# A change to a kernel

A Trainium2 kernel in Tile. Each change is traced through the code before it is run; then its result is given, and at the end why.

## The inputs

From the reference program:

~~~python
D_MODEL = 1024
BATCH = 1
SEQ = 256
DEPTH = 2
GRID_W = 64
CTX_LEN = 256
EPS = 1e-6
CONV_CH = 512
CONV_WIDTH = 31
N_HEADS = 8
HEAD_DIM = 64
V_DIM = 2 * HEAD_DIM
QK_W = N_HEADS * 2 * HEAD_DIM
ATTN_W = N_HEADS * V_DIM
Q_BLOCK = 128
ROPE_BASE = 10000.0
POOL_CH = 512
POOL_WINDOWS = (2, 4, 8, 16)
POOL_GROUP = POOL_CH // len(POOL_WINDOWS)
N_BRANCH = 3
D_FF = -(-(8 * D_MODEL) // (3 * 256)) * 256
N_MOD = 6
COL_A = 0
COL_Q = COL_A + 2 * CONV_CH
COL_K = COL_Q + QK_W
COL_V = COL_K + QK_W
COL_P = COL_V + ATTN_W
COL_G = COL_P + POOL_CH
IN_W = COL_G + N_BRANCH * D_MODEL
kernel_name = "hybrid_conv_diffattn_pool_dit_block"
_drawn_inputs = setup_inputs
def setup_inputs(seed: int = 0) -> dict:
    key = jax.random.key(seed)
    ks = jax.random.split(key, 32)
    f32 = jnp.float32
    nrm = lambda k, shape, s: jax.random.normal(k, shape, f32) * s
    gain = lambda k, shape: 1.0 + 0.02 * jax.random.normal(k, shape, f32)
    L = DEPTH
    return {
        "x": nrm(ks[0], (BATCH, SEQ, D_MODEL), 1.0),
        "c": nrm(ks[1], (BATCH, D_MODEL), 1.0),
        "ctx": nrm(ks[2], (BATCH, CTX_LEN, D_MODEL), 1.0),
        "c_ctx": nrm(ks[3], (D_MODEL,), 1.0),
        "w_mod": nrm(ks[4], (L, D_MODEL, N_MOD * D_MODEL), 0.5 * D_MODEL ** -0.5),
        "b_mod": nrm(ks[5], (L, N_MOD * D_MODEL), 0.02),
        "g_pre_mix": gain(ks[6], (L, D_MODEL)),
        "g_post_mix": gain(ks[7], (L, D_MODEL)),
        "w_in": nrm(ks[8], (L, D_MODEL, IN_W), D_MODEL ** -0.5),
        "b_gate": nrm(ks[9], (L, N_BRANCH * D_MODEL), 0.02),
        "conv_w": nrm(ks[10], (L, CONV_WIDTH, CONV_CH), CONV_WIDTH ** -0.5),
        "conv_b": nrm(ks[11], (L, CONV_CH), 0.02),
        "conv_ln_g": gain(ks[12], (L, CONV_CH)),
        "conv_ln_b": nrm(ks[13], (L, CONV_CH), 0.02),
        "w_conv_out": nrm(ks[14], (L, CONV_CH, D_MODEL), CONV_CH ** -0.5),
        "lam_q1": nrm(ks[15], (L, HEAD_DIM), 0.1),
        "lam_k1": nrm(ks[16], (L, HEAD_DIM), 0.1),
        "lam_q2": nrm(ks[17], (L, HEAD_DIM), 0.1),
        "lam_k2": nrm(ks[18], (L, HEAD_DIM), 0.1),
        "subln_g": gain(ks[19], (L, V_DIM)),
        "w_attn_out": nrm(ks[20], (L, ATTN_W, D_MODEL), ATTN_W ** -0.5),
        "w_pool_group": nrm(ks[21], (L, len(POOL_WINDOWS), POOL_GROUP, POOL_GROUP), POOL_GROUP ** -0.5),
        "pool_scale": 1.0 + 0.1 * jax.random.normal(ks[22], (L, POOL_CH), f32),
        "w_pool_out": nrm(ks[23], (L, POOL_CH, D_MODEL), POOL_CH ** -0.5),
        "w_out": nrm(ks[24], (L, D_MODEL, D_MODEL), D_MODEL ** -0.5),
        "g_pre_ffn": gain(ks[25], (L, D_MODEL)),
        "g_post_ffn": gain(ks[26], (L, D_MODEL)),
        "w_ffn_in": nrm(ks[27], (L, D_MODEL, 2 * D_FF), D_MODEL ** -0.5),
        "w_ffn_out": nrm(ks[28], (L, D_FF, D_MODEL), D_FF ** -0.5),
    }
def setup_inputs(seed=0):
    import zlib
    import numpy as np
    out = dict(_drawn_inputs(seed))
    spreads = {}
    factors = {'g_pre_mix': 5.967,
     'g_post_mix': 6.734,
     'b_gate': 8.0,
     'conv_b': 7.842,
     'conv_ln_g': 8.0,
     'conv_ln_b': 8.0,
     'lam_q1': 6.421,
     'lam_k1': 7.343,
     'lam_q2': 6.376,
     'lam_k2': 5.691,
     'subln_g': 8.0,
     'g_pre_ffn': 4.916,
     'g_post_ffn': 7.072}
    for name, (base, spread) in spreads.items():
        noise = np.random.default_rng([zlib.crc32(name.encode()), seed]).standard_normal(out[name].shape)
        drawn = base * np.exp(spread * noise) if base else spread * noise
        out[name] = __import__('jax').numpy.asarray(drawn.astype(out[name].dtype))
    for name, factor in factors.items():
        out[name] = (out[name] * factor).astype(out[name].dtype)
    return out
~~~

## The kernel

This version passes the check below. Parts that the changes do not touch are left out, as marked.

~~~python
import math
from collections import deque
from contextlib import ExitStack
import numpy as np
import concourse.bass as bass
import concourse.bacc as bacc
import concourse.tile as tile
from concourse import mybir
from concourse.bass_utils import run_bass_kernel_spmd
F32 = mybir.dt.float32
F32R = mybir.dt.float32r
AF = mybir.ActivationFunctionType
ALU = mybir.AluOpType
AX = mybir.AxisListType
PSUM = bass.MemoryType.PSUM
P = 128
D = 1024
KC = D // P
SEQ = 256
CTX = 256
NT = SEQ + CTX
DEPTH = 2
EPS = 1e-6
CONV_CH = 512
NCC = CONV_CH // P
CONV_W = 31
NH = 8
HD = 64
GRID_W = 64
# ... lines 30 to 38 left out
UW = 1024
O_BM = 0
O_GM = 48
O_GF = 56
O_BG = 64
O_CW = 88
O_CB = O_CW + NCC * CONV_W
O_LG = O_CB + 4
O_LB = O_LG + 4
O_SG = O_LB + 4
O_PS = O_SG + 1
NS = O_PS + 4
C_ID = 0
C_COS = 128
C_SIN = C_COS + SEQ
C_SEL = C_SIN + SEQ
C_OH = C_SEL + 2
C_ONE = C_OH + 63
C_EDGE = C_ONE + 1
NCONST = C_EDGE + 64
# ... lines 59 to 71 stand in the diff
        for name, gofs in (("po", 2 * D), ("co", 0)):
            for n in range(KC):
                order.append(("in", l, COL_G + gofs + n * P))
                if n % 2 == 0:
                    order.append((name, l, n // 2))
        for hf in range(2):
            order += [("wo", l, hf, kp) for kp in range(4)]
        for i in range(NFF):
            order += [("fi", l, i * P), ("fi", l, DFF + i * P)]
        for hf in range(2):
            order += [("fo", l, hf, kp) for kp in range(NFF // 2)]
    return order
def lay_unit(key, w):
    kind, l = key[0], key[1]
    if kind in ("in", "fi", "ao"):
        m = w[{"in": "w_in", "fi": "w_ffn_in", "ao": "w_attn_out"}[kind]][l]
        c = key[2] * P if kind == "ao" else key[2]
        return m[:, c:c + P].reshape(KC, P, P).transpose(1, 0, 2).reshape(P, UW)
    if kind in ("po", "co"):
        m = w[{"po": "w_pool_out", "co": "w_conv_out"}[kind]][l]
# ... lines 92 to 98 left out
    hf, kp = key[2], key[3]
# ... lines 100 to 107 left out
def lay_consts():
# ... lines 109 to 111 left out
    row = (tok // GRID_W).astype(np.float32)
    col = (tok % GRID_W).astype(np.float32)
    half = HD // 2
# ... lines 115 to 131 left out
def lay_params(w):
    prm = np.zeros((DEPTH, P, NS), np.float32)
# ... lines 134 to 143 left out
    prm[:, :, O_LG:O_LG + 4] = cm(w["conv_ln_g"], 4)
    prm[:, :, O_LB:O_LB + 4] = cm(w["conv_ln_b"], 4)
    prm[:, :, O_SG] = w["subln_g"]
    prm[:, :, O_PS:O_PS + 4] = cm(w["pool_scale"], 4)
    return prm
def lay_mod(w):
    m = w["w_mod"].reshape(DEPTH, 2, 4, P, 24, 256)
    return np.ascontiguousarray(m.transpose(0, 4, 1, 3, 2, 5)).reshape(
        DEPTH * 48, P, UW)
class Net:
    def __init__(self, ctx, tc, io):
        self.tc, self.nc, self.io = tc, tc.nc, io
        self.sb = ctx.enter_context(tc.tile_pool(name="sb", bufs=1))
        self.pp = ctx.enter_context(tc.tile_pool(name="pp", bufs=1, space=PSUM))
        self.dr = ctx.enter_context(tc.tile_pool(name="dr", bufs=1,
                                                 space=bass.MemoryType.DRAM))
        self.order = weight_order()
        self.prepped = deque()
        self.ui = 0
# ... lines 163 to 170 stand in the diff
        return self.sb.tile(shape, dt, tag=tag, name=f"{tag}{self.k}",
# ... lines 172 to 181 stand in the diff
    def prep(self):
        nc = self.nc
        key = self.order[self.pi]
        n = 512 if key[0] == "grp" else UW
        raw = self.t("raw", [P, UW])
        nc.sync.dma_start(out=raw[:, :n], in_=self.io["w"][self.pi, :, :n])
        hi = self.t("hi", [P, UW], F32R)
        lo = self.t("lo", [P, UW], F32R)
        nc.scalar.activation(hi[:, :n], raw[:, :n], AF.Copy)
        nc.vector.tensor_tensor(out=lo[:, :n], in0=raw[:, :n],
                                in1=hi[:, :n].bitcast(F32), op=ALU.subtract)
        self.prepped.append((key, hi, lo))
        self.pi += 1
    def unit(self, *key):
        while self.pi < len(self.order) and self.pi <= self.ui + self.AHEAD:
            self.prep()
        k, hi, lo = self.prepped.popleft()
        assert k == key, (k, key)
        self.ui += 1
        return hi, lo
    def step(self, n):
        while n > 0 and self.bg:
            self.bg.popleft()()
            n -= 1
    def drain(self):
        self.step(len(self.bg))
    def mm3(self, out, s, m, start, stop):
        (sh, sl), (mh, ml) = s, m
        mm = self.nc.tensor.matmul
        mm(out, sh, mh, start=start, stop=False)
        mm(out, sh, ml, start=False, stop=False)
        mm(out, sl, mh, start=False, stop=stop)
    def gemm_cm(self, out, u, acts, t0, t1, base=0):
        hi, lo = u
        n = len(acts)
        for k in range(n):
            c = slice((base + k) * P, (base + k + 1) * P)
            ah, al = acts[k]
            self.mm3(out, (hi[:, c], lo[:, c]), (ah[:, t0:t1], al[:, t0:t1]),
                     k == 0, k == n - 1)
    def split(self, hi, lo, src, lo_eng=None):
# ... lines 223 to 241 stand in the diff
            col = slice(part * 256, part * 256 + 256)
            for v in range(2 if l < DEPTH - 1 else 1):
                G = self.G[l, j, v]
                nc.tensor.matmul(ps[:, 256:512],
                                 self.sel[:, v:v + 1].to_broadcast([P, P]), rows,
                                 start=True, stop=True)
                rb = self.t("row", [P, 512])
                post = "g_post_mix" if j == 2 else "g_post_ffn"
                nc.sync.dma_start(
                    out=rb[:, 0:256],
                    in_=self.io["b_mod"][l:l + 1, j * D + col.start:j * D + col.stop]
                    .to_broadcast([P, 256]))
                nc.sync.dma_start(out=rb[:, 256:512],
                                  in_=self.io[post][l:l + 1, col].to_broadcast([P, 256]))
                nc.vector.tensor_tensor(out=G[:, col], in0=ps[:, 256:512],
                                        in1=rb[:, 0:256], op=ALU.add)
                nc.vector.tensor_tensor(out=G[:, col], in0=G[:, col], in1=rb[:, 256:512],
                                        op=ALU.mult)
            return
# ... lines 261 to 281 stand in the diff
            self.modv[l, j] = self.sb.tile([P, KC, 2], F32, tag=f"modv{j}",
                                           name=f"modv{l}_{j}", bufs=2)
    def new_G(self, l, j):
        for v in range(2 if l < DEPTH - 1 else 1):
            self.G[l, j, v] = self.t("G", [P, D])
    def load_params(self, l):
        nc = self.nc
        prm = self.sb.tile([P, NS], F32, tag="prm", name=f"prm{l}", bufs=2)
        nc.sync.dma_start(out=prm, in_=self.io["prm"][l])
        self.prm[l] = prm
    def rstd(self, ss, n, bias=None):
        r = self.st()
        self.nc.scalar.activation(r, ss, AF.Sqrt, scale=1.0 / n,
                                  bias=self.eps if bias is None else bias)
        self.nc.vector.reciprocal(out=r, in_=r)
        return r
    def stats(self, x, junk):
        nc = self.nc
        ss = self.st(2)
# ... lines 301 to 305 left out
    def affine_half(self, l, js, jc, H, tt, xs, i):
        nc = self.nc
        v = 0 if tt < 2 else 1
        S, sh = self.modv[l, jc], self.modv[l, js]
# ... lines 310 to 313 left out
        for c in range(4):
            kc = 4 * i + c
# ... lines 316 to 319 left out
            else:
                nc.scalar.activation(xs[i][:, sl], pt[:, sl], AF.Identity,
                                     scale=S[:, kc, v:v + 1], bias=sh[:, kc, v:v + 1])
        hi = H[0][i][:, :, tt * P:(tt + 1) * P]
        lo = H[1][i][:, :, tt * P:(tt + 1) * P]
        src = xs[i].rearrange("p (c t) -> p c t", c=4)
        self.split(hi, lo, src)
    def new_H(self):
        H = ([self.t("H", [P, 4, 512], F32R) for _ in range(2)],
             [self.t("H", [P, 4, 512], F32R) for _ in range(2)])
        acts = [(H[0][k // 4][:, k % 4, :], H[1][k // 4][:, k % 4, :])
                for k in range(KC)]
        return H, acts
    def norm_to_h(self, l, js, jc, H, tt, x, xs):
        nc = self.nc
        r = self.stats(x, xs)
        for i in range(2):
            nc.vector.tensor_scalar(xs[i], x[i], r, None, op0=ALU.mult)
        for i in range(2):
            self.affine_half(l, js, jc, H, tt, xs, i)
    def residual(self, l, jg, tt, y0, ss0, ps1, x, t1):
        nc = self.nc
        G = self.G[l, jg, 0 if tt < 2 else 1]
# ... lines 343 to 358 stand in the diff
        return y0, ss
    def out_proj(self, l, kind, nkp, acts, ntt, x, jg, tail, last):
        def mm(ps, u, kp, tt):
            hi, lo = u
            for kk in range(2):
                ah, al = acts[2 * kp + kk]
                c = slice(kk * 512, kk * 512 + 512)
                ts = slice(tt * P, (tt + 1) * P)
# ... lines 367 to 380 stand in the diff
            for tt in range(ntt):
                mm(pss[tt], u, kp, tt)
            self.step(1)
        us = [(kp, self.unit(kind, l, 1, kp)) for kp in range(nkp - last, nkp)]
        groups = [[tt] for tt in range(min(2, ntt))] + ([[2, 3]] if ntt > 2 else [])
        for grp in groups:
            for kp, u in us:
# ... lines 388 to 394 stand in the diff
    def rope_split(self, ps, scale, n):
        nc = self.nc
        q = self.c2("T")
        nc.scalar.activation(q[:, :n], ps[:, :n], AF.Copy, scale=scale)
        sh = self.t("sh", [P, SEQ])
        nc.vector.stream_shuffle(sh, q[:, 0:SEQ], [(i + 16) % 32 for i in range(32)])
        nc.vector.tensor_tensor(out=q[:, 0:SEQ], in0=q[:, 0:SEQ], in1=self.cos,
                                op=ALU.mult)
        nc.gpsimd.tensor_tensor(out=sh, in0=sh, in1=self.sin, op=ALU.mult)
        nc.vector.tensor_tensor(out=q[:, 0:SEQ], in0=q[:, 0:SEQ], in1=sh, op=ALU.add)
        hi, lo = self.c2("Q", F32R), self.c2("Q", F32R)
        self.split(hi[:, :n], lo[:, :n], q[:, :n])
        return hi, lo
    def lam_of(self, l):
        nc = self.nc
        lam_init = 0.8 - 0.6 * math.exp(-0.3 * l)
        lv = self.t("row", [P, 512])[:, 0:256]
        nc.sync.dma_start(out=lv, in_=self.io["lam"][l:l + 1, :].to_broadcast([P, 256]))
        v = lv.rearrange("p (a b d) -> p a b d", a=2, b=2)
        nc.vector.tensor_tensor(out=v[:, :, 0, :], in0=v[:, :, 0, :], in1=v[:, :, 1, :],
                                op=ALU.mult)
        s = self.st(2)
        nc.vector.tensor_reduce(out=s, in_=v[:, :, 0, :], axis=AX.X, op=ALU.add)
        nc.scalar.activation(s, s, AF.Exp)
        lam = self.sb.tile([P, 1], F32, tag="lam", name=f"lam{l}", bufs=2)
        nc.vector.tensor_tensor(out=lam, in0=s[:, 0:1], in1=s[:, 1:2], op=ALU.subtract)
        nc.vector.tensor_scalar(lam, lam, lam_init, None, op0=ALU.add)
        sg = self.sb.tile([P, 1], F32, tag="sg", name=f"sg{l}", bufs=2)
        nc.vector.tensor_scalar(sg, self.prm[l][:, O_SG:O_SG + 1], 1.0 - lam_init, None,
                                op0=ALU.mult)
# ... lines 425 to 431 stand in the diff
                ah, al = acts[2 * kp + kk]
                ts, c = slice(tt * P, (tt + 1) * P), slice(kk * 512, kk * 512 + 512)
                self.mm3(pss[tt], (ah[:, ts], al[:, ts]), (hi[:, c], lo[:, c]),
                         kp == 0 and kk == 0, kp == 3 and kk == 1)
        if first is not None:
            for kp in range(4):
                first(kp)
                u = self.unit("v", l, hf, kp)
                for tt in range(4):
                    mm(kp, u, tt)
        else:
            us = [self.unit("v", l, hf, kp) for kp in range(4)]
            for grp in ([0], [1], [2, 3]):
                for kp in range(4):
                    for tt in grp:
                        mm(kp, us[kp], tt)
        out = []
        for tt in range(4):
            hi, lo = self.c2("V", F32R), self.c2("V", F32R)
# ... lines 451 to 453 left out
    def scores(self, q, k, qt, k0, lam):
        nc = self.nc
        n = NT - k0
        es = []
        ss = self.st(2)
        mx = self.st(2)
        pss = [self.ps("s") for _ in range(2)]
        for a, b in ((0, 0), (0, 1), (1, 0)):
            for j in range(2):
                rp = slice(64 * j, 64 * j + 64)
                nc.tensor.matmul(pss[j][:, :n], q[a][rp, qt * P:(qt + 1) * P],
                                 k[b][rp, k0:NT], start=(a == 0 and b == 0),
                                 stop=(a == 1))
        for j in range(2):
            nc.vector.tensor_reduce(out=mx[:, j:j + 1], in_=pss[j][:, :n], axis=AX.X,
                                    op=ALU.max, negate=True)
            e = self.c2("E")
            nc.scalar.activation(e[:, :n], pss[j][:, :n], AF.Exp, bias=mx[:, j:j + 1],
                                 accum_out=ss[:, j:j + 1])
            es.append(e)
# ... lines 474 to 488 stand in the diff
            a = [self.scores(q, k, 2 * grp + i, k0, lam) for i in range(2)]
            nk = (NT - k0) // P
            for pr in range(nk // 2):
                pt = self.ps("t")
                for c in range(2):
                    for i in range(2):
                        nc.tensor.transpose(
                            pt[:, c * 256 + i * P:c * 256 + (i + 1) * P],
                            a[i][:, (2 * pr + c) * P:(2 * pr + c + 1) * P], self.ident)
                hi, lo = self.c2("A", F32R), self.c2("A", F32R)
                self.split(hi, lo, pt)
                for c in range(2):
                    kc = 2 * pr + c
                    vh, vl = V[k0 // P + kc]
                    s = slice(c * 256, c * 256 + 256)
# ... lines 504 to 521 stand in the diff
        for h in range(NH):
            bc = self.ps("t")
            nc.tensor.matmul(bc[:, :n], self.ident[0:NH, h:h + 1].to_broadcast([NH, P]),
                             rs[0:NH, :n], start=True, stop=True)
            nc.vector.scalar_tensor_tensor(out=os[h][:, :n], in0=os[h][:, :n], scalar=sg,
                                           in1=bc[:, :n], op0=ALU.mult, op1=ALU.mult)
            hi, lo = self.c2("V", F32R), self.c2("V", F32R)
# ... lines 529 to 534 stand in the diff
        n = nseq * SEQ
# ... lines 536 to 542 stand in the diff
                                        prm[:, O_CB + i:O_CB + i + 1], op0=ALU.mult,
                                        op1=ALU.add)
            return f
        def tap(i, d):
            def f():
                s = d - CONV_W // 2
                a, b = max(0, -s), min(SEQ, SEQ - s)
                w = O_CW + i * CONV_W + d
                av = accs[i][:, :n].rearrange("p (q t) -> p q t", q=nseq)[:, :, a:b]
                uv = us[i][:, :n].rearrange("p (q t) -> p q t", q=nseq)[:, :, a + s:b + s]
                nc.vector.scalar_tensor_tensor(out=av, in0=uv, scalar=prm[:, w:w + 1],
# ... lines 554 to 566 stand in the diff
            mu = total(accs)
            sq = []
# ... lines 569 to 582 stand in the diff
            for i in range(NCC):
                nc.vector.tensor_tensor(out=accs[i][:, :n], in0=accs[i][:, :n],
                                        in1=s2[:, :n], op=ALU.mult)
            for i in range(NCC):
                nc.scalar.activation(accs[i][:, :n], accs[i][:, :n], AF.Silu,
                                     scale=prm[:, O_LG + i:O_LG + i + 1],
                                     bias=prm[:, O_LB + i:O_LB + i + 1])
            for i in range(NCC):
                hi, lo = self.c2("E", F32R), self.c2("Q", F32R)
                self.split(hi[:, :n], lo[:, :n], accs[i][:, :n])
                out.append((hi[:, :n], lo[:, :n]))
        tasks = []
# ... lines 595 to 609 stand in the diff
            nc.gpsimd.memset(a[:, 8 + SEQ:W], 0.0)
            nc.scalar.activation(a[:, 8:8 + SEQ], p[:, s * SEQ:(s + 1) * SEQ], AF.Copy)
            src, n, d = a, W, 1
            for i in range(g + 1):
                dst = b0 if i % 2 == 0 else b1
                n -= d
                nc.gpsimd.tensor_tensor(out=dst[:, :n], in0=src[:, 0:n],
                                        in1=src[:, d:d + n], op=ALU.add)
                src, d = dst, d * 2
            o = 8 - w // 2
            sv = src[:, o:o + SEQ]
            ov = out[:, s * SEQ:(s + 1) * SEQ]
            nc.gpsimd.tensor_scalar(ov, sv, 1.0 / w, None, op0=ALU.mult)
            def edge(v):
                return bass.AP(v.tensor, v.offset, [v.ap[0], [SEQ - 8, 2], [1, 8]])
            nc.gpsimd.tensor_tensor(
                out=edge(ov), in0=edge(sv),
                in1=self.edges[:, g * 16:g * 16 + 16].rearrange("p (a b) -> p a b", a=2),
                op=ALU.mult)
            nc.gpsimd.tensor_tensor(out=ov, in0=ov, in1=a[:, 8:8 + SEQ], op=ALU.subtract)
        n = nseq * SEQ
        hi, lo = self.c2("E", F32R), self.c2("E", F32R)
        self.split(hi[:, :n], lo[:, :n], out[:, :n])
        return hi, lo
    def layer(self, l, H, acts, first, xin, xnext, tail):
        nc = self.nc
        need_ctx = l < DEPTH - 1
        nseq = 2 if need_ctx else 1
# ... lines 638 to 644 stand in the diff
        self.new_G(l, 2)
        fill = deque(range(8, 12))
        for h in range(NH):
            if h == 4:
                V1 = self.v_proj(l, 1, acts)
            qk = []
            for col, sc, m in ((COL_Q, HD ** -0.5, n), (COL_K, 1.0, NT)):
                u = self.unit("in", l, col + h * P)
# ... lines 653 to 700 stand in the diff
            else:
                m = ms[n_]
                nc.vector.tensor_tensor(out=gs[:, :n], in0=py[:, :n], in1=gs[:, :n],
                                        op=ALU.mult)
                nc.gpsimd.tensor_tensor(out=m[:, :n], in0=m[:, :n], in1=gs[:, :n],
                                        op=ALU.add)
            if branch == 0:
                hi, lo = self.c2("V", F32R), self.c2("V", F32R)
                self.split(hi[:, :n], lo[:, :n], m[:, :n])
                mhl.append((hi[:, :n], lo[:, :n]))
        for n_ in range(KC):
            merge(1, n_, yb, ("ao", l, n_), 0)
            self.step(6)
        hi, lo = self.unit("grp", l)
        yc = []
        for g in range(4):
            ps = self.ps("g")
            c = slice(g * P, (g + 1) * P)
# ... lines 719 to 721 left out
            nc.scalar.activation(z[:, :n], ps[:, :n], AF.Copy,
                                 scale=prm[:, O_PS + g:O_PS + g + 1])
# ... lines 724 to 726 left out
        for n_ in range(KC):
# ... lines 728 to 730 left out
        self.drain()
        x = self.load_x(xin, ntt, "Q")
        self.new_modv_fill(l)
        for n_ in range(KC):
# ... lines 735 to 738 left out
            if n_ >= 4 and self.fill:
                self.fill.popleft()()
        while self.fill:
            self.fill.popleft()()
        H2, acts2 = self.new_H()
        xs_d = self.dr.tile([ntt, P, D], F32, name=f"xs{l}_0", tag=f"xs{l}_0")
# ... lines 745 to 748 left out
        self.out_proj(l, "wo", 4, mhl, ntt, x, 2, mid, 4 if need_ctx else 2)
        tags = ["V"] * 16 + ["O"] * 8 + ["Q"] * 8 + ["E"] * 6 + ["A"] * 6
        self.new_G(l, 5)
        fill = deque((l, b) for b in range(20, 24))
        if l + 1 < DEPTH:
            self.load_params(l + 1)
            self.new_modv(l + 1)
            for part in range(4):
                fill.append((l + 1, part))
# ... lines 758 to 764 stand in the diff
            hi, lo = self.c2(tags[2 * i], F32R), self.c2(tags[2 * i + 1], F32R)
            self.split(hi[:, :n], lo[:, :n], s[:, :n])
            fa.append((hi[:, :n], lo[:, :n]))
        i0 = 0
# ... lines 769 to 775 stand in the diff
                        self.gemm_cm(pss[i][j][:, t0:t0 + SEQ], us[i][j], acts2, t0,
                                     t0 + SEQ)
            for i in range(2):
# ... lines 779 to 785 stand in the diff
            if fill:
                self.mod_block(*fill.popleft())
        while fill:
            self.mod_block(*fill.popleft())
        x = self.load_x(xs_d, ntt, "V")
        self.out_proj(l, "fo", NFF // 2, fa, ntt, x, 5, tail, 4 if need_ctx else 2)
    def new_modv_fill(self, l):
        self.fill = deque()
        for part in range(4):
            for j in (3, 4):
                self.fill.append(lambda b=j * 4 + part: self.mod_block(l, b))
    def load_x(self, src, ntt, tag):
        x = []
        for tt in range(ntt):
            xt = [self.c2(tag), self.c2(tag)]
            for i in range(2):
                self.nc.sync.dma_start(out=xt[i], in_=src[tt, :, i * 512:(i + 1) * 512])
            x.append(xt)
        return x
    def run(self):
        nc, io = self.nc, self.io
        self.prm, self.modv, self.G = {}, {}, {}
# ... lines 808 to 811 left out
        self.ident = const[:, C_ID:C_ID + P]
        self.cos = const[:, C_COS:C_COS + SEQ]
        self.sin = const[:, C_SIN:C_SIN + SEQ]
        self.sel = const[:, C_SEL:C_SEL + 2]
        self.onehot = const[:, C_OH:C_OH + 63]
        self.edges = const[:, C_EDGE:C_EDGE + 64]
        self.ones512 = const[:, C_ONE:C_ONE + 1].to_broadcast([P, P])
        self.eps = self.sb.tile([P, 1], F32, tag="eps", name="eps")
        nc.vector.memset(self.eps, EPS)
        self.cc = self.sb.tile([P, KC, 32], F32, tag="cc", name="cc")
        nc.vector.memset(self.cc, 0.0)
        for v in range(2):
            nc.scalar.activation(self.cc[:, :, v], cvec[:, v, :], AF.Silu)
        self.load_params(0)
        self.new_modv(0)
        x = self.load_x(io["x"], 4, "V")
        H, acts = self.new_H()
        for tt in range(4):
            junk = (self.c2("T"), self.c2("T"))
# ... lines 831 to 839 stand in the diff
                for tt in range(4):
                    nc.tensor.transpose(pt[:, tt * P:(tt + 1) * P], x[tt][i][:, cs],
                                        self.ident)
                h = self.c2("T")
                S, sh = self.modv[0, 1], self.modv[0, 0]
                nc.vector.tensor_scalar(h[:, 0:SEQ], pt[:, 0:SEQ], S[:, c, 0:1],
                                        sh[:, c, 0:1], op0=ALU.mult, op1=ALU.add)
                nc.scalar.activation(h[:, SEQ:NT], pt[:, SEQ:NT], AF.Identity,
                                     scale=S[:, c, 1:2], bias=sh[:, c, 1:2])
                self.split(acts[c][0], acts[c][1], h)
        xin = io["x"]
        for l in range(DEPTH):
            if l + 1 < DEPTH:
                xnext = self.dr.tile([4, P, D], F32, name=f"xs{l}_1", tag=f"xs{l}_1")
                Hn, actsn = self.new_H_later()
                def tail(tt, xt, tmp, xnext=xnext, l=l):
                    if self.Hn is None:
                        self.Hn, acts_ = self.new_H()
                        self.actsn.extend(acts_)
# ... lines 859 to 863 left out
            else:
                xnext = None
                def tail(tt, xt, tmp):
                    for i in range(2):
                        nc.sync.dma_start(
                            out=io["out"][tt, :, i * 512:(i + 1) * 512], in_=xt[i])
            self.layer(l, H, acts, first if l == 0 else None, xin, xnext, tail)
            if xnext is not None:
                xin, H, acts = xnext, self.Hn, self.actsn
    def new_H_later(self):
        self.Hn, self.actsn = None, []
        return self.Hn, self.actsn
def build(shapes):
    nc = bacc.Bacc("TRN2", target_bir_lowering=False, num_devices=1)
# ... lines 878 to 884 stand in the diff
    "w": (len(weight_order()), P, UW),
    "wmod": (DEPTH * 48, P, UW),
    "prm": (DEPTH, P, NS),
    "const": (P, NCONST),
    "cvec": (P, 2, KC),
    "x": (4, P, D),
    "b_mod": (DEPTH, 6 * D),
    "g_post_mix": (DEPTH, D),
    "g_post_ffn": (DEPTH, D),
    "lam": (DEPTH, 4 * HD),
}
def lay_inputs(w):
    order = weight_order()
    units = np.empty((len(order), P, UW), np.float32)
    for i, key in enumerate(order):
        units[i] = lay_unit(key, w)
    cv = np.stack([w["c"][0], w["c_ctx"]]).reshape(2, KC, P).transpose(2, 0, 1)
    return {
# ... lines 903 to 911 left out
        "lam": np.concatenate([w["lam_q1"], w["lam_k1"], w["lam_q2"], w["lam_k2"]],
                              axis=1),
# ... lines 914 to 920 left out
~~~

## The check

Each version is built for the chip and then run in the instruction-level simulator with its race detector on. The run must end, and the outputs must be finite and agree with the reference within bounds. A version can fail by a data race, a semaphore race, a deadlock, NaN or inf, wrong values, a read of memory that it has not written, or a refusal by the build. The simulator fills memory that was never written with NaN and refuses most reads of bytes that still belong to an earlier tile. Tile gives a tile its slot at its first write; tiles of one tag take their slots in the order in which the code first writes them, while other ready work may be reordered; a deadlock over slots is found when the kernel is built.

## Change 1, to the kernel above

~~~diff
--- before.py
+++ after.py
@@ -59,13 +59,18 @@
 def weight_order():
     order = []
     for l in range(DEPTH):
+        glu = []
+        for i in range(NCC):
+            glu += [("in", l, i * P), ("in", l, CONV_CH + i * P)]
+        if l == DEPTH - 1:
+            order += glu
         for hf in range(2):
             order += [("v", l, hf, kp) for kp in range(4)]
             for h in range(4 * hf, 4 * hf + 4):
                 order += [("in", l, COL_Q + h * P), ("in", l, COL_K + h * P)]
-        for i in range(NCC):
-            order += [("in", l, i * P), ("in", l, CONV_CH + i * P)]
         order += [("in", l, COL_P + g * P) for g in range(4)]
+        if l < DEPTH - 1:
+            order += glu
         for n in range(KC):
             order += [("in", l, COL_G + D + n * P), ("ao", l, n)]
         order += [("grp", l)]
@@ -163,8 +168,9 @@
         self.pi = 0
         self.bg = deque()
         self.k = 0
+        self.half = {}
     BUFS = {"raw": 3, "hi": 4, "lo": 4, "mod": 2, "H": 4, "V": 16, "O": 8, "Q": 8,
-            "E": 6, "A": 6, "T": 6, "G": 2, "row": 2, "rows": 2, "st": 24, "sh": 2,
+            "E": 6, "A": 6, "T": 4, "S": 2, "G": 2, "row": 2, "rows": 2, "st": 24, "sh": 2,
             "modv": 2}
     def t(self, tag, shape, dt=F32):
         self.k += 1
@@ -172,10 +178,18 @@
                             bufs=self.BUFS[tag])
     def c2(self, tag, dt=F32, n=512):
         return self.t(tag, [P, 512], dt)[:, 0:n]
+    def cn(self, tag, n):
+        if n == 512:
+            return self.c2(tag)
+        if self.half.get(tag) is None:
+            self.half[tag] = self.c2(tag)
+            return self.half[tag][:, 0:256]
+        t, self.half[tag] = self.half[tag], None
+        return t[:, 256:512]
     def ps(self, tag):
         self.k += 1
         return self.pp.tile([P, 512], F32, tag="ps" + tag, name=f"ps{tag}{self.k}",
-                            bufs={"g": 4, "s": 2, "t": 2}[tag])
+                            bufs={"g": 3, "s": 2, "t": 2, "o": 1}[tag])
     def st(self, n=1):
         return self.t("st", [P, 8])[:, 0:n]
     AHEAD = 3
@@ -223,19 +237,32 @@
         self.nc.scalar.activation(hi, src, AF.Copy)
         (lo_eng or self.nc.vector).tensor_tensor(out=lo, in0=src, in1=hi.bitcast(F32),
                                                  op=ALU.subtract)
-    def mod_block(self, l, b, bias_rows=None):
+    def mod_load(self, l, b, tag=None):
+        raws = []
+        src = self.io["wmod"]
+        for kh in range(2):
+            if tag is None:
+                raw = self.t("mod", [P, UW])
+                self.nc.sync.dma_start(out=raw, in_=src[l * 48 + b * 2 + kh])
+                raws += [raw[:, kk * 256:(kk + 1) * 256] for kk in range(4)]
+            else:
+                for i in range(2):
+                    raw = self.c2(tag.popleft())
+                    self.nc.sync.dma_start(
+                        out=raw, in_=src[l * 48 + b * 2 + kh, :, i * 512:(i + 1) * 512])
+                    raws += [raw[:, 0:256], raw[:, 256:512]]
+        return raws
+    def mod_block(self, l, b, raws=None):
         nc = self.nc
         j, part = b // 4, b % 4
+        if raws is None:
+            raws = self.mod_load(l, b)
         ps = self.ps("t")
-        for kh in range(2):
-            raw = self.t("mod", [P, UW])
-            nc.sync.dma_start(out=raw, in_=self.io["wmod"][l * 48 + b * 2 + kh])
-            for kk in range(4):
-                nc.tensor.matmul(ps[32 * kk:32 * kk + 32, 0:256],
-                                 self.cc[:, 4 * kh + kk, :],
-                                 raw[:, kk * 256:(kk + 1) * 256],
-                                 start=(kh == 0), stop=(kh == 1),
-                                 tile_position=(0, 32 * kk), skip_group_check=True)
+        for k in range(KC):
+            kk = k % 4
+            nc.tensor.matmul(ps[32 * kk:32 * kk + 32, 0:256], self.cc[:, k, :], raws[k],
+                             start=(k < 4), stop=(k >= 4),
+                             tile_position=(0, 32 * kk), skip_group_check=True)
         rows = self.t("rows", [P, 256])
         nc.scalar.activation(rows, ps[:, 0:256], AF.Copy)
         if j in (2, 5):
@@ -261,21 +288,20 @@
         dst = self.modv[l, j]
         prm = self.prm[l]
         for c in range(2):
-            kc = 2 * part + c
-            nc.tensor.matmul(ps[:, 256 + 2 * c:258 + 2 * c], rows[:, c * P:(c + 1) * P],
-                             self.sel, start=True, stop=True)
-        for c in range(2):
-            kc = 2 * part + c
-            src = ps[:, 256 + 2 * c:258 + 2 * c]
-            bm = prm[:, O_BM + j * 8 + kc:O_BM + j * 8 + kc + 1]
-            if j in (0, 3):
-                nc.vector.tensor_scalar(dst[:, kc, :], src, bm, None, op0=ALU.add)
-            else:
-                g = O_GM if j == 1 else O_GF
-                nc.vector.tensor_scalar(dst[:, kc, :], src, bm, 1.0, op0=ALU.add,
-                                        op1=ALU.add)
-                nc.vector.tensor_scalar(dst[:, kc, :], dst[:, kc, :],
-                                        prm[:, g + kc:g + kc + 1], None, op0=ALU.mult)
+            nc.tensor.transpose(ps[:, 256 + c * P:256 + (c + 1) * P],
+                                rows[:, c * P:(c + 1) * P], self.ident)
+        kc = slice(2 * part, 2 * part + 2)
+        d = dst[:, kc, :]
+        nc.vector.tensor_reduce(
+            out=d, in_=ps[:, 256:512].rearrange("p (c j v) -> p c v j", c=2, j=4)[:, :, 0:2],
+            axis=AX.X, op=ALU.add)
+        def col(o):
+            return prm[:, o + 2 * part:o + 2 * part + 2].unsqueeze(2).to_broadcast([P, 2, 2])
+        nc.vector.tensor_tensor(out=d, in0=d, in1=col(O_BM + j * 8), op=ALU.add)
+        if j in (1, 4):
+            nc.vector.scalar_tensor_tensor(out=d, in0=d, scalar=1.0,
+                                           in1=col(O_GM if j == 1 else O_GF),
+                                           op0=ALU.add, op1=ALU.mult)
     def new_modv(self, l):
         for j in (0, 1, 3, 4):
             self.k += 1
@@ -343,16 +369,15 @@
         ss1 = self.st()
         nc.scalar.activation(t1, ps1, AF.Square, accum_out=ss1)
         r = self.rstd(ss1, D, bias=ss0)
-        nc.vector.scalar_tensor_tensor(out=t1, in0=ps1, scalar=r, in1=G[:, 512:1024],
-                                       op0=ALU.mult, op1=ALU.mult)
-        nc.vector.scalar_tensor_tensor(out=y0, in0=y0, scalar=r, in1=G[:, 0:512],
-                                       op0=ALU.mult, op1=ALU.mult)
-        nc.vector.tensor_tensor(out=x[0], in0=x[0], in1=y0, op=ALU.add)
-        nc.vector.tensor_tensor(out=x[1], in0=x[1], in1=t1, op=ALU.add)
-    def evict_y0(self, ps):
+        nc.vector.tensor_tensor(out=t1, in0=ps1, in1=G[:, 512:1024], op=ALU.mult)
+        nc.vector.scalar_tensor_tensor(out=x[1], in0=t1, scalar=r, in1=x[1],
+                                       op0=ALU.mult, op1=ALU.add)
+        nc.vector.scalar_tensor_tensor(out=x[0], in0=y0, scalar=r, in1=x[0],
+                                       op0=ALU.mult, op1=ALU.add)
+    def evict_y0(self, ps, G):
         nc = self.nc
         y0 = self.c2("T")
-        nc.scalar.activation(y0, ps, AF.Copy)
+        nc.vector.tensor_tensor(out=y0, in0=ps, in1=G[:, 0:512], op=ALU.mult)
         ss = self.st()
         nc.scalar.activation(ps, ps, AF.Square, accum_out=ss)
         nc.vector.tensor_scalar(ss, ss, 1.0 / D, EPS, op0=ALU.mult, op1=ALU.add)
@@ -367,14 +392,14 @@
                 self.mm3(ps, (ah[:, ts], al[:, ts]), (hi[:, c], lo[:, c]),
                          kp == 0 and kk == 0, kp == nkp - 1 and kk == 1)
         y = {}
-        pss = [self.ps("g") for _ in range(ntt)]
+        pss = [self.ps("gggo"[tt]) for tt in range(ntt)]
         for kp in range(nkp):
             u = self.unit(kind, l, 0, kp)
             for tt in range(ntt):
                 mm(pss[tt], u, kp, tt)
             self.step(1)
         for tt in range(ntt):
-            y[tt] = self.evict_y0(pss[tt])
+            y[tt] = self.evict_y0(pss[tt], self.G[l, jg, 0 if tt < 2 else 1])
         pss = [self.ps("s" if tt < 2 else "g") for tt in range(ntt)]
         for kp in range(nkp - last):
             u = self.unit(kind, l, 1, kp)
@@ -388,7 +413,7 @@
                 for tt in grp:
                     mm(pss[tt], u, kp, tt)
             for tt in grp:
-                t1 = self.c2("T")
+                t1 = self.c2("S")
                 y0, ss0 = y[tt]
                 self.residual(l, jg, tt, y0, ss0, pss[tt], x[tt], t1)
                 tail(tt, x[tt], (y0, t1))
@@ -425,7 +450,7 @@
         return lam, sg
     def v_proj(self, l, hf, acts, first=None):
         nc = self.nc
-        pss = [self.ps("g") for _ in range(4)]
+        pss = [self.ps(t) for t in ("gggo" if first is not None else "ggss")]
         def mm(kp, u, tt):
             hi, lo = u
             for kk in range(2):
@@ -474,15 +499,14 @@
         r = self.st(2)
         nc.vector.reciprocal(out=r, in_=ss)
         nc.vector.tensor_tensor(out=r[:, 1:2], in0=r[:, 1:2], in1=lam, op=ALU.mult)
-        nc.gpsimd.tensor_scalar(es[1][:, :n], es[1][:, :n], r[:, 1:2], None,
-                                op0=ALU.mult)
+        nc.scalar.activation(es[1][:, :n], es[1][:, :n], AF.Copy, scale=r[:, 1:2])
         nc.vector.scalar_tensor_tensor(out=es[0][:, :n], in0=es[0][:, :n],
                                        scalar=r[:, 0:1], in1=es[1][:, :n],
                                        op0=ALU.mult, op1=ALU.subtract)
         return es[0]
     def head(self, l, h, q, k, V, lam, need_ctx):
         nc = self.nc
-        po = self.ps("t")
+        po = self.ps("o")
         hc = slice((h % 4) * P, (h % 4) * P + P)
         for grp in range(2 if need_ctx else 1):
             k0 = 0 if grp == 0 else SEQ
@@ -504,18 +528,18 @@
                     self.mm3(po[:, grp * 256:grp * 256 + 256], (vh[:, hc], vl[:, hc]),
                              (hi[:, s], lo[:, s]), kc == 0, kc == nk - 1)
         n = NT if need_ctx else SEQ
-        o = self.c2("O")
+        o = self.cn("O", n)
         nc.scalar.activation(o[:, :n], po[:, :n], AF.Copy)
         return o
     def subln(self, os, sg, n):
         nc = self.nc
-        ssq = self.ps("t")
+        ssq = self.ps("o")
         for h in range(NH):
-            sq = self.c2("T")
+            sq = self.c2("row")
             nc.scalar.activation(sq[:, :n], os[h][:, :n], AF.Square)
             nc.tensor.matmul(ssq[0:32, :n], self.onehot[:, 31 - h:63 - h], sq[:, :n],
                              start=(h == 0), stop=(h == NH - 1))
-        rs = self.c2("T")
+        rs = self.c2("row")
         nc.scalar.activation(rs[0:NH, :n], ssq[0:NH, :n], AF.Sqrt, bias=self.eps[0:NH])
         nc.vector.reciprocal(out=rs[0:NH, :n], in_=rs[0:NH, :n])
         acts = []
@@ -529,6 +553,22 @@
             self.split(hi[:, :n], lo[:, :n], os[h][:, :n])
             acts.append((hi[:, :n], lo[:, :n]))
         return acts
+    def glu(self, l, acts, n, after_first):
+        nc = self.nc
+        us = []
+        for i in range(NCC):
+            pa, pg = self.ps("g"), self.ps("g")
+            self.gemm_cm(pa[:, :n], self.unit("in", l, i * P), acts, 0, n)
+            self.gemm_cm(pg[:, :n], self.unit("in", l, CONV_CH + i * P), acts, 0, n)
+            sgm = self.c2("S")
+            nc.scalar.activation(sgm[:, :n], pg[:, :n], AF.Sigmoid)
+            u = self.cn("Q" if n == NT else "O", n)
+            nc.vector.tensor_tensor(out=u[:, :n], in0=pa[:, :n], in1=sgm[:, :n],
+                                    op=ALU.mult)
+            us.append(u)
+            if i == 0 and after_first is not None:
+                after_first()
+        return us
     def conv_tasks(self, l, us, nseq, out):
         nc = self.nc
         prm = self.prm[l]
@@ -536,7 +576,7 @@
         accs = []
         def first(i):
             def f():
-                acc = self.c2("Q")
+                acc = self.cn("Q" if nseq == 2 else "O", n)
                 accs.append(acc)
                 w = O_CW + i * CONV_W + CONV_W // 2
                 nc.vector.tensor_scalar(acc[:, :n], us[i][:, :n], prm[:, w:w + 1],
@@ -554,13 +594,13 @@
                                                in1=av, op0=ALU.mult, op1=ALU.add)
             return f
         def total(src):
-            t = self.c2("T")
+            t = self.c2("row")
             nc.gpsimd.tensor_tensor(out=t[:, :n], in0=src[0][:, :n], in1=src[1][:, :n],
                                     op=ALU.add)
             for i in range(2, NCC):
                 nc.gpsimd.tensor_tensor(out=t[:, :n], in0=t[:, :n], in1=src[i][:, :n],
                                         op=ALU.add)
-            ps = self.ps("t")
+            ps = self.ps("o")
             nc.tensor.matmul(ps[:, :n], self.ones512, t[:, :n], start=True, stop=True)
             return ps
         def norm():
@@ -569,14 +609,14 @@
             for i in range(NCC):
                 nc.vector.tensor_tensor(out=accs[i][:, :n], in0=accs[i][:, :n],
                                         in1=mu[:, :n], op=ALU.subtract)
-            t = self.c2("T")
-            s2 = self.c2("T")
+            t = self.c2("row")
+            s2 = self.c2("row")
             nc.scalar.activation(t[:, :n], accs[0][:, :n], AF.Square)
             for i in range(1, NCC):
                 nc.scalar.activation(s2[:, :n], accs[i][:, :n], AF.Square)
                 nc.gpsimd.tensor_tensor(out=t[:, :n], in0=t[:, :n], in1=s2[:, :n],
                                         op=ALU.add)
-            var = self.ps("t")
+            var = self.ps("o")
             nc.tensor.matmul(var[:, :n], self.ones512, t[:, :n], start=True, stop=True)
             nc.scalar.activation(s2[:, :n], var[:, :n], AF.Sqrt, bias=self.eps)
             nc.vector.reciprocal(out=s2[:, :n], in_=s2[:, :n])
@@ -595,15 +635,14 @@
         for i in range(NCC):
             tasks.append(first(i))
             tasks += [tap(i, d) for d in range(CONV_W) if d != CONV_W // 2]
-        tasks.append(norm)
-        return tasks
+        return tasks, norm
     def pool_group(self, l, g, p, nseq):
         nc = self.nc
         w = WINDOWS[g]
-        out = self.c2("T")
+        out = self.c2("A")
         W = SEQ + 16
         for s in range(nseq):
-            a = self.c2("A")[:, :W]
+            a = self.c2("V")[:, :W]
             b0 = self.c2("A")[:, :W]
             b1 = self.c2("A")[:, :W] if g > 0 else None
             nc.gpsimd.memset(a[:, 0:8], 0.0)
@@ -638,7 +677,13 @@
         n = nseq * SEQ
         ntt = 2 * nseq
         prm = self.prm[l]
-        os = []
+        os, yb, ya = [], [], []
+        def os_to_yb():
+            yb.extend(self.subln(os, sg, n))
+        if not need_ctx:
+            us = self.glu(l, acts, n, None)
+            taps, norm = self.conv_tasks(l, us, nseq, ya)
+            self.bg.extend(taps)
         V = self.v_proj(l, 0, acts, first)
         lam, sg = self.lam_of(l)
         pend = None
@@ -653,48 +698,43 @@
                 ps = self.ps("g")
                 self.gemm_cm(ps[:, :m], u, acts, 0, m)
                 qk.append(self.rope_split(ps, sc, m))
+                self.step(8)
             if pend is not None:
                 os.append(self.head(l, *pend, lam, need_ctx))
             pend = (h, qk[0], qk[1], V if h < 4 else V1)
             if h % 2 == 0 and fill:
                 self.mod_block(l, fill.popleft())
         os.append(self.head(l, *pend, lam, need_ctx))
-        us = []
-        for i in range(NCC):
-            pa, pg = self.ps("g"), self.ps("g")
-            self.gemm_cm(pa[:, :n], self.unit("in", l, i * P), acts, 0, n)
-            self.gemm_cm(pg[:, :n], self.unit("in", l, CONV_CH + i * P), acts, 0, n)
-            sgm = self.c2("T")
-            nc.scalar.activation(sgm[:, :n], pg[:, :n], AF.Sigmoid)
-            u = self.c2("Q")
-            nc.vector.tensor_tensor(out=u[:, :n], in0=pa[:, :n], in1=sgm[:, :n],
-                                    op=ALU.mult)
-            us.append(u)
-            if i == 0:
-                yb = self.subln(os, sg, n)
-        ya = []
-        self.bg.extend(self.conv_tasks(l, us, nseq, ya))
         pooled = []
         for g in range(4):
             ps = self.ps("g")
             self.gemm_cm(ps[:, :n], self.unit("in", l, COL_P + g * P), acts, 0, n)
             pooled.append(self.pool_group(l, g, ps, nseq))
             self.step(6)
+        if need_ctx:
+            us = self.glu(l, acts, n, lambda: os_to_yb())
+            taps, norm = self.conv_tasks(l, us, nseq, ya)
+            self.bg.extend(taps + [norm])
+        else:
+            self.drain()
+            os_to_yb()
+            self.bg.append(norm)
         ms = []
         mhl = []
         def merge(branch, n_, yact, u_y, base):
-            pg, py = self.ps("g"), self.ps("g")
+            t = "gs"[n_ % 2]
+            pg, py = self.ps(t), self.ps(t)
             u = self.unit("in", l, COL_G + branch * D + n_ * P)
             self.gemm_cm(pg[:, :n], u, acts, 0, n)
             u_y = self.unit(*u_y) if u_y is not None else self.last_u
             self.last_u = u_y
             self.gemm_cm(py[:, :n], u_y, yact, 0, n, base)
-            gs = self.c2("T")
+            gs = self.c2("S")
             nc.scalar.activation(gs[:, :n], pg[:, :n], AF.Sigmoid,
                                  bias=prm[:, O_BG + branch * 8 + n_:
                                           O_BG + branch * 8 + n_ + 1])
             if branch == 1:
-                m = self.c2("O")
+                m = self.cn("O", n)
                 nc.vector.tensor_tensor(out=m[:, :n], in0=py[:, :n], in1=gs[:, :n],
                                         op=ALU.mult)
                 ms.append(m)
@@ -758,7 +798,7 @@
                 fill.append((l + 1, 4 + part))
         fa = []
         def pair(i, pu, pg):
-            s = self.c2("T")
+            s = self.c2("S")
             nc.scalar.activation(s[:, :n], pu[:, :n], AF.Silu)
             nc.vector.tensor_tensor(out=s[:, :n], in0=pg[:, :n], in1=s[:, :n],
                                     op=ALU.mult)
@@ -769,7 +809,7 @@
         if need_ctx:
             us = [(self.unit("fi", l, i * P), self.unit("fi", l, DFF + i * P))
                   for i in range(2)]
-            pss = [(self.ps("g"), self.ps("g")) for _ in range(2)]
+            pss = [(self.ps(t), self.ps(t)) for t in "gs"]
             for t0 in (0, SEQ):
                 for i in range(2):
                     for j in range(2):
@@ -779,7 +819,8 @@
                 pair(i, *pss[i])
             i0 = 2
         for i in range(i0, NFF):
-            pu, pg = self.ps("g"), self.ps("g")
+            t = "gs"[i % 2]
+            pu, pg = self.ps(t), self.ps(t)
             self.gemm_cm(pu[:, :n], self.unit("fi", l, i * P), acts2, 0, n)
             self.gemm_cm(pg[:, :n], self.unit("fi", l, DFF + i * P), acts2, 0, n)
             pair(i, pu, pg)
@@ -831,9 +872,15 @@
             r = self.stats(x[tt], junk)
             for i in range(2):
                 nc.vector.tensor_scalar(x[tt][i], x[tt][i], r, None, op0=ALU.mult)
+        loads = {}
+        tags = {0: "Q", 1: "O", 2: "AAAAAAEE", 3: "EEEEVVVV"}
+        for kp in range(4):
+            for j in (0, 1):
+                loads[kp, j] = self.mod_load(0, 4 * j + kp, deque((tags[kp] * 8)[4 * j:]))
+            self.prep()
         def first(kp):
             for j in (0, 1):
-                self.mod_block(0, 4 * j + kp)
+                self.mod_block(0, 4 * j + kp, loads[kp, j])
             for c in (2 * kp, 2 * kp + 1):
                 pt = self.ps("t")
                 i, cs = c // 4, slice((c % 4) * P, (c % 4 + 1) * P)
@@ -878,7 +925,7 @@
     io = {n: nc.dram_tensor(n, s, F32, kind="ExternalInput").ap()
           for n, s in shapes.items()}
     io["out"] = nc.dram_tensor("out", (2, P, D), F32, kind="ExternalOutput").ap()
-    with tile.TileContext(nc) as tc, ExitStack() as ctx:
+    with tile.TileContext(nc, schedule_with_timeline_sim=True) as tc, ExitStack() as ctx:
         Net(ctx, tc, io).run()
     return nc
 SHAPES = {
~~~

### Trace

1. Hunks in order.
 - `weight_order`: the `glu` keys move to the front of the last layer, and after the pool keys in layer 0.
 - `BUFS`: T goes 6 to 4 and S 2 is new. `cn` pairs 256-wide halves of a 512 tile. PSUM becomes g 3, s 2, t 2, o 1.
 - `mod_load`/`mod_block`: loads are separated from matmuls; the sel matmuls become two transposes, one `tensor_reduce` and broadcast adds.
 - `residual`/`evict_y0`: G is applied at eviction; t1 moves to S.
 - `out_proj`, `v_proj`, `head`, `subln`, `total`, `norm`, `merge`, FFN: new PSUM tags; scratch moves to `row` and `S`.
 - `scores`: one scale moves from Pool to ScalarE.
 - `pool_group`: `out` in A, `a` in V.
 - `layer`: glu first in layer 1, with taps stepped between heads.
 - `run`: preloads and four `prep` calls; `build` gains a scheduling flag.

2. Unit order. Is every `assert k == key` met? Layer 0 calls v, heads 0–3, v, heads 4–7, pool, `glu`, merges; the order lists the same. Layer 1 calls `glu`, v, heads, v, heads, pool, merges; `if l == DEPTH - 1: order += glu` matches. Inside `glu` the keys are `i * P`, then `CONV_CH + i * P`, as listed.

3. Early preps. Four calls in `run` give pi = 4, the hi/lo depth. The first `unit` tests 4 <= 0 + 3, false, so no fifth tile is made before unit 0 is popped. The next tests 4 <= 4 and preps unit 4, whose write follows unit 0's matmuls. No cycle.

4. Preload slots. Each block pops four tags. kp 0: 8 Q. kp 1: 8 O. kp 2: "AAAA" then "AAEE", so 6 A and 2 E. kp 3: "EEEE" then "VVVV", making 6 E, and 4 V beside x's 8 V of 16. Every count fits. For Q and O the slice `[4*j:]` of eight characters leaves four at j = 1, enough. The matmuls in `first(kp)` release them, and V outputs are written after the last `first`. On the default path two `mod` tiles are loaded before the matmuls, and the tag has two.

5. Modulation arithmetic. `raws` is kh-major with four pieces each, so `raws[k]` pairs with `self.cc[:, k, :]`, start for k < 4 and stop for k >= 4, as before. Each kk writes another 32-partition quadrant, and the Trainium skill on PSUM makes the cleared zero region per bank and quadrant, so the four groups do not disturb each other. `rows` is filled on all 128 partitions. Transposing gives column 32*kk + v, and "p (c j v) -> p c v j" with j = 4, v = 32, cut to 0:2, sums kk. The output is [P,2,2], matching `dst[:, kc, :]`. The second transpose clears bits, not the data of the first. Bias column O_BM + 8j + 2part + c equals the old one; (d+1)*g equals the old result. The name `col` is also a slice in the j 2/5 branch, but that branch returns earlier. `unsqueeze` before a broadcast is not printed elsewhere, a small build risk.

6. Residual. Is G complete before `evict_y0`? G[l,2] gets blocks 8–11 at h = 0, 2, 4, 6; G[l,5] is finished by `while fill`. VectorE reads `ps` into y0 before ScalarE squares `ps` in place, a dependency Tile orders. x + r*(G*ps) is the old sum. Four y0 tiles exactly fill T; t1 has S, so the shrink leaves no waiter.

7. PSUM. 3 + 2 + 2 + 1 = 8 banks. "gggo" takes 3 g and 1 o while `first` uses t. "ggss" at h == 4 precedes `head(3)`, whose scores want s later. In `norm`, mu (o) is consumed by the subtracts before var (o) is written. FFN's first pairs hold g, g, s, s. Each merge takes two of g or of s. No cycle of holders forms within a tag.

8. `row` with two slots. `norm`: total's t dies at its matmul, then t and s2 are two live tiles. `subln`: sq rotates and rs comes last. Neither runs inside the other or inside a G block. Closed.

9. O halves in layer 1. glu: us0–3 fill tiles 0 and 1. Tasks are 31 per channel, 16 steps per head. acc0 comes at h 0; acc1 is task 31, within the 32 steps done by h 1, before head 0: tile 2. os0, os1: tile 3. acc2 is task 62, within 64 at h 3, with os2: tile 4. os3 comes at h 4; acc3 is task 93, within 96 at h 5: tile 5. os4, os5: tile 6; os6, os7: tile 7. That is eight tiles for eight slots, sixteen calls, so no half is left open. `ms` then needs four tiles: us tiles are free after `drain`, and os tiles 3, 6 and 7 after `subln`, both emitted before the merges. Does mixing an acc with an os strand one? Tiles 4 and 5 wait for norm, but the four needed slots come from 0, 1, 3, 6 and 7.

10. Pool. `pooled` needs 8 E tiles against 6 slots, so group 3's split waits for the g = 0 product. Its `out` now holds one A meanwhile, leaving five; the g = 0 product needs no tile of group 3. `a` in V comes after all 16 V tiles of v_proj, is read last by a Pool subtract before the split, and yb follows. In layer 1, ya's E tiles are now first written ahead of the group product's outputs; the tags of those outputs are left out, so that pairing cannot be checked here.

11. Operands. `AF.Copy` with a per-partition scale has the same form as the z line. Pool touches only SBUF tiles in `pool_group` and `total`. The Trainium skill says nothing about `schedule_with_timeline_sim`.

12. Weighing. No printed line yields a race, unwritten read or wrong index. The riskiest new access is the shared O halves, closed by the eight-tile count and `self.drain()` before `os_to_yb()`. What remains is a slot cycle through unseen tags in layer 1, or a refusal of the broadcast call or flag. The forecast is a pass.

Verdict before the run: it passes the check (chance of passing: 77 in 100).

### Result

The version passed the check.

## Why change 1 passed

A near version deadlocked:

~~~text
DeadlockException: Deadlock detected!
Tile E662_2732 (needed by I-2734, InstTensorTensor from kernel.py::238) is waiting for a slot of tag 'E' of pool 'sb' (bufs=6); all of that tag's slots are held by E635_2613, E636_2614, E648_2671, E649_2672, E654_2706, E661_2731.
Tile V718_2943 (needed by I-2945, InstActivation from kernel.py::237) is waiting for a slot of tag 'V' of pool 'sb' (bufs=16); all of that tag's slots are held by V668_2767, V671_2780, V697_2894, V698_2895, V700_2901, V701_2902, V703_2908, V704_2909, V706_2915, V707_2916, V709_2922, V710_2923, V712_2929, V713_2930, V715_2936, V716_2937.
[cut]
~~~

From that version to this one:

~~~diff
--- before.py
+++ after.py
@@ -640,5 +640,5 @@
         nc = self.nc
         w = WINDOWS[g]
-        out = self.c2("E")
+        out = self.c2("A")
         W = SEQ + 16
         for s in range(nseq):
~~~

The tightest place is tag E in `pool_group`. Each of four groups writes `hi, lo = self.c2("E", F32R), self.c2("E", F32R)`, eight tiles for six slots, all kept for the later group products. The line that keeps it right is `out = self.c2("A")`: the split's source takes no E slot.

The near version used `out = self.c2("E")`. Counting tile names back from the message, in layer 0, E635/E636 and E648/E649 are the splits of groups 0 and 1, E654 is group 2's `out`, E661 its `hi`, and E662 its `lo`. That is 2+2+1+1 = 6 slots held. `lo` is written by the subtract that reads `out`, so E654 cannot be released before E662 has a slot. V718 waits on this and closes the circle: V668 and V671 fit group 3's two `a` tiles, which are freed only by the subtract into group 3's `out`, an E tile behind E662. The other 14 holders fit yb's first seven pairs. The merges that read yb come before `self.unit("grp", l)`, so the products that would free E635 wait in turn.

Now groups 0 to 2 fill the six slots exactly. Group 3's split waits only for the group-0 product, while its `out` holds one A slot; by then the subtract into `out` has freed both `a` tiles, so yb and the merges can go on. The rule comes from the code's `BUFS` and the message: a tile whose last reader writes a new tile must not hold a slot that tile needs. Tile finds this while building.

The trace in hindsight. The forecast was right. Step 10 decided it: eight E tiles against six slots, group 3 waiting for the group-0 product, and `out` held in A meanwhile. It did not count group 2, where the near version stops at six held. The recounts hold, among them sixteen O halves in eight tiles, eight PSUM banks, sixteen V tiles, and key preps stopping at four. Step 10 leaned on left-out lines for the product's inputs and output tags. The pass settles that doubt for layer 1, and the doubts over the `unsqueeze` broadcast and the scheduling flag at build; it shows nothing about a chip (not run there).

To carry over. When scratch moves to another pool tag, count that tag group by group at the split: kept results, plus the source still being read, plus both new tiles, must fit its slots unless work that does not wait for the new tiles frees the slots they lack.
